# A change to a kernel

A Trainium2 kernel in Tile. Each change is traced through the code before it is run; then its result is given, and at the end why.

## The reference

~~~python
import numpy as np
def setup_inputs():
    B, S, D = 8, 8192, 512
    return {
        "x": np.random.randn(B, S, D).astype(np.float32),
        "lengths": np.random.randint(16, S, size=(B,)).astype(np.int64),
        "w": np.random.randn(D, D).astype(np.float32),
    }
def reference(x, lengths, w):
    B, S, D = x.shape
    pos = np.arange(S)[None, :, None]
    mask = (pos < lengths[:, None, None]).astype(np.float32)
    masked = x * mask
    cs = np.cumsum(masked, axis=1)
    midpoints = (lengths // 2).clip(0)
    b_idx = np.arange(B)
    mid_features = cs[b_idx, midpoints, :]
    return np.matmul(mid_features[:, None, :], w).squeeze(1).astype(np.float32)
import numpy as _np_drawn
_drawn = setup_inputs
def setup_inputs():
    _np_drawn.random.seed(118111574)
    return _drawn()
~~~

## The kernel

This version passes the check below.

~~~python
from contextlib import ExitStack
import concourse.bass as bass
import concourse.tile as tile
from concourse import mybir
from concourse._compat import with_exitstack
F32 = mybir.dt.float32
I32 = mybir.dt.int32
ALU = mybir.AluOpType
AX = mybir.AxisListType
P = 128
@with_exitstack
def kernel_body(
    ctx: ExitStack,
    tc: tile.TileContext,
    x: bass.AP,
    lengths: bass.AP,
    w: bass.AP,
    out: bass.AP,
):
    nc = tc.nc
    ctx.enter_context(nc.allow_non_contiguous_dma(reason="lengths"))
    ctx.enter_context(nc.allow_low_precision(reason="whole numbers below 2**24"))
    B, S, D = x.shape
    U = 16
    KC = D // P
    R = 2
    UB = S // U
    TOP, HEAD = 64, 256
    FRONT = B * (HEAD - TOP) // P
    PARTS = 2
    BU = B * TOP // P // PARTS
    HU = HEAD // U
    C = -(-B * (S // 2 // U + 1 - HU) // P)
    FAR = 1 << 17
    IDLE = 4
    HALF = 2
    UH = U // HALF
    xu = x.rearrange("b (q u) d -> (b q) (u d)", u=U)
    xh = x.rearrange("b (q u) d -> (b q) (u d)", u=UH)
    lens_words = lengths.tensor.reshape([B]).bitcast(I32).ap().rearrange("(o t) -> o t", o=1)
    ctx.enter_context(tc.tile_critical(no_gpsimd_drain=True))
    def sb(name, shape, dt=F32):
        return ctx.enter_context(nc.sbuf_tensor(name, shape, dt))
    def ps(name, shape):
        return ctx.enter_context(nc.psum_tensor(name, shape, F32))
    def sem(name):
        return tc.alloc_semaphore(name)
    xt = sb("xt", [P, R, U * D])
    xl = sb("xl", [P, U * D])
    wt = sb("wt", [P, KC, D])
    lens = sb("lens", [1, 2 * B], I32)
    xb = sb("xb", [P, PARTS, BU * D])
    none = sb("none", [1, B])
    l16 = sb("l16", [1, B], I32)
    l2 = sb("l2", [1, B], I32)
    mm_ = sb("mm_", [1, B])
    row = sb("row", [1, 2 * (B + 1)])
    row2 = sb("row2", [1, 2 * B + 1])
    up_i = sb("up_i", [1, 1], I32)
    count = sb("count", [1, 1], I32)
    zero = sb("zero", [1, D], mybir.dt.bfloat16)
    ones = sb("ones", [1, P])
    p4 = sb("p4", [P, 1], I32)
    at_i = sb("at_i", [P, C], I32)
    v_i = sb("v_i", [P, C * U], I32)
    r_i = sb("r_i", [P, FRONT + PARTS * BU, B], I32)
    h_f = sb("h_f", [P, B], I32)
    off = sb("off", [P, B])
    r_f = sb("r_f", [P, FRONT + PARTS * BU, B])
    v_f = sb("v_f", [P, C * U])
    z = sb("z", [P, C, B + 2])
    ge = sb("ge", [P, C, B + 1])
    idx = sb("idx", [P, C], I32)
    early = sb("early", [P, C, U, B])
    wc = sb("wc", [P, C, U * B])
    wr = sb("wr", [P, R * U * B])
    now = sb("now", [P, R], I32)
    at_l = sb("at_l", [P, HALF])
    ge_l = sb("ge_l", [P, HALF, B + 1])
    z_l = sb("z_l", [P, HALF, B + 1])
    sum_l = sb("sum_l", [P, HALF])
    idx_l = sb("idx_l", [P, HALF], I32)
    v_l = sb("v_l", [P, HALF, UH])
    early_l = sb("early_l", [P, HALF, UH, B])
    wl = sb("wl", [P, U, B])
    wb = sb("wb", [P, PARTS * BU, B])
    pick_i = sb("pick_i", [P, KC, B], I32)
    pick = sb("pick", [P, KC, B])
    fold = sb("fold", [P, B])
    s_sb = sb("s_sb", [P, D])
    c_sb = sb("c_sb", [P, P])
    mf_sb = sb("mf_sb", [P, KC, B])
    o_sb = sb("o_sb", [P, D // 2])
    s_ps = ps("s_ps", [P, D])
    c_ps = ps("c_ps", [P, P])
    mf_ps = ps("mf_ps", [P, KC * B])
    o_ps = ps("o_ps", [P, P])
    bc_ps = ps("bc_ps", [P, D])
    b2_ps = ps("b2_ps", [P, D])
    idle_ps = ps("idle_ps", [P, D])
    s_full = [sem(f"full{k}") for k in range(R)]
    s_last = [sem(f"last{k}") for k in range(HALF)]
    s_back = [sem(f"back{k}") for k in range(PARTS)]
    s_w = [sem(f"w{k}") for k in range(3)]
    s_front, s_len, s_out, s_pool, s_dve, s_pe, s_done, s_wr, s_rdy, s_zero, s_act, s_now = (
        sem(n) for n in ("front", "len", "out", "pool", "dve", "pe", "done", "wr", "rdy", "zero", "act", "now"))
    END = "gather_end"
    HALVES = [slice(0, D // 2), slice(D // 2, D)]
    QUARTERS = [slice(0, D // 2, 2), slice(1, D // 2, 2), slice(2 * P, 3 * P), slice(3 * P, D)]
    W_AT = (0, 2, 3)
    def weights_of(s):
        return wr[:, s * U * B:(s + 1) * U * B]
    def ring(eng, name, left, body):
        for s in range(R):
            with nc.body(f"{name}_0_{s}", valid_engines=[eng.engine]):
                eng.br_cmp(left, s, f"{name}_1_{s}", f"{name}_end", "IS_GT")
            with nc.body(f"{name}_1_{s}", valid_engines=[eng.engine]):
                body(s)
                if s == R - 1:
                    eng.reg_sub(left, left, R)
                eng.br(f"{name}_0_{(s + 1) % R}")
    def sync(sp):
        left = sp.alloc_register("left_sp")
        full = sp.alloc_register("full_sp")
        have = sp.alloc_register("have_sp")
        sp.reg_mov(full, 16)
        sp.reg_mov(have, 1)
        sp.wait_ge(s_dve, marks["front"])
        sp.load(left, count[:])
        sp.reg_sub(left, left, 1)
        sp.wait_ge(s_zero, 1)
        sp.wait_ge(s_front, 16)
        sp.sem_inc(s_rdy, HALF)
        sp.br("sy_0_0")
        def relay(s):
            sp.wait_ge(s_wr, have)
            sp.wait_ge(s_full[s], full)
            sp.sem_inc(s_rdy, 1)
            sp.reg_add(have, have, 1)
            if s == R - 1:
                sp.reg_add(full, full, 16)
        ring(sp, "sy", left, relay)
        with nc.body("sy_end", valid_engines=[sp.engine]):
            sp.wait_ge(s_dve, marks["wl"])
            for h in range(HALF):
                sp.wait_ge(s_last[h], 16)
                sp.sem_inc(s_rdy, 1)
            sp.wait_ge(s_dve, marks["out"])
            store(sp, 0)
            sp.br(END)
    def scalar(act):
        act.memzero(xl[:, FRONT * D:]).then_inc(s_zero, 1)
        left = act.alloc_register("left_act")
        turn = act.alloc_register("turn_act")
        act.wait_ge(s_dve, marks["w"])
        for s in range(R):
            act.copy(out=weights_of(s), in_=wc[:, s]).then_inc(s_wr, 1)
        act.load(left, count[:])
        act.reg_sub(left, left, 1 + R)
        act.reg_mov(turn, 1)
        act.br("ac_0_0")
        def weigh(s):
            act.wait_ge(s_done, turn)
            c = act.snap(turn)
            act.copy(out=now[:, s:s + 1], in_=idx[:, bass.ds(c + (R - 1), 1)]).then_inc(s_now, 1)
            act.copy(out=weights_of(s),
                     in_=wc[:, bass.ds(c + (R - 1), 1)].rearrange("p c e -> p (c e)"),
                     ).then_inc(s_wr, 1)
            act.reg_add(turn, turn, 1)
        ring(act, "ac", left, weigh)
        with nc.body("ac_end", valid_engines=[act.engine]):
            act.wait_ge(s_pe, 7)
            for j in range(2):
                act.copy(out=o_sb[64:64 + B, j * P:(j + 1) * P],
                         in_=o_ps[64 + 32 * j:64 + 32 * j + B, :P]).then_inc(s_act, 1)
            act.wait_ge(s_act, 2)
            store(act, 1)
            act.br(END)
    def store(eng, g):
        eng.dma_start(out=out[:, HALVES[g]], in_=o_sb[64 * g:64 * g + B]).then_inc(s_out, 16)
    def gpsimd(pool):
        pool.iota(r_i[:, FRONT:], pattern=[[B * TOP // PARTS, PARTS], [B, BU], [-BU, B]], base=0,
                  channel_multiplier=BU).then_inc(s_pool, 1)
        pool.wait_ge(s_pool, 1)
        for k in range(4):
            pool.iota(at_i[32 * k:32 * k + 32], pattern=[[P, C]],
                      base=64 * (k % 2) + 8 * (k // 2) + 63 * 8 * k,
                      channel_multiplier=16).then_inc(s_pool, 1)
        pool.wait_ge(s_pool, 5)
        pool.iota(r_i[:, :FRONT], pattern=[[B, FRONT], [-FRONT, B]], base=B * TOP,
                  channel_multiplier=FRONT)
        pool.iota(pick_i[:], pattern=[[-32, KC], [-1, B]], base=0, channel_multiplier=1,
                  ).then_inc(s_pool, 1)
        def fetch(to, units, at, n, full):
            pool.indirect_dma_start(
                out=to, out_offset=None, in_=units,
                in_offset=bass.IndirectOffsetOnAxis(ap=at, axis=0),
                bounds_check=n - 1, oob_is_err=False).then_inc(full, 16)
        left = pool.alloc_register("left_pool")
        pool.wait_ge(s_dve, marks["count"])
        pool.load(left, count[:])
        pool.reg_sub(left, left, 1)
        pool.wait_ge(s_dve, marks["idx"])
        pool.br("gp_a_0")
        for c in range(R):
            with nc.body(f"gp_a_{c}", valid_engines=[pool.engine]):
                pool.br_cmp(left, c, f"gp_b_{c}", "gp_rows", "IS_GT")
            with nc.body(f"gp_b_{c}", valid_engines=[pool.engine]):
                fetch(xt[:, c], xu, idx[:, c:c + 1], B * UB, s_full[c])
                pool.br(f"gp_a_{c + 1}" if c + 1 < R else "gp_rows")
        with nc.body("gp_rows", valid_engines=[pool.engine]):
            pool.iota(v_i[:], pattern=[[P * U, C], [1, U]], base=HEAD, channel_multiplier=0,
                      ).then_inc(s_pool, 1)
            pool.reg_sub(left, left, R)
            pool.br("gp_0_0")
        def gather(s):
            pool.sem_inc(s_now, -1)._wait_ge(s_now, 1)
            fetch(xt[:, s], xu, now[:, s:s + 1], B * UB, s_full[s])
        ring(pool, "gp", left, gather)
        with nc.body("gp_end", valid_engines=[pool.engine]):
            pool.wait_ge(s_pe, 3)
            pool.wait_ge(s_dve, marks["idx_l"])
            for h in range(HALF):
                fetch(xl[:, h * UH * D:(h + 1) * UH * D], xh, idx_l[:, h:h + 1], B * S // UH,
                      s_last[h])
            for f in range(PARTS):
                rows = slice(f * TOP // PARTS, (f + 1) * TOP // PARTS)
                pool.dma_start(out=xb[:, f], in_=x[:, rows].rearrange(
                    "b (q u) d -> q b (u d)", u=BU)).then_inc(s_back[f], 16)
            pool.dma_start(out=wt[:, :2], in_=w[HALVES[0]].rearrange("(p k) d -> p k d", k=2),
                           ).then_inc(s_w[0], 16)
            for k in (2, 3):
                pool.dma_start(out=wt[:, k], in_=w[QUARTERS[k]]).then_inc(s_w[k - 1], 16)
            pool.drain()
            pool.wait_ge(s_out, 32)
            pool.br(END)
    marks = {}
    done = [0]
    def vector(dve):
        def step(do, *args, wait=True, **kw):
            if done[0] and wait:
                dve.wait_ge(s_dve, done[0])
            do(*args, **kw).then_inc(s_dve, 1)
            done[0] += 1
        def fill(t, value):
            step(dve.memset, t, float(value), wait=False)
        def mark(name):
            marks[name] = done[0]
        tt = dve.tensor_tensor
        ts = dve.tensor_scalar
        stt = dve.scalar_tensor_tensor
        fill(ones[:], 1)
        fill(zero[:], 0)
        fill(none[:], 0)
        fill(row[:, :1], 0)
        fill(row[:, B + 1:B + 2], HU)
        fill(row[:, 2 * B + 1:], FAR)
        mark("ones")
        dve.wait_ge(s_pool, 1)
        step(ts, out=p4[:], in0=r_i[:, FRONT, :1], scalar1=3, scalar2=None,
             op0=ALU.logical_shift_right)
        dve.wait_ge(s_pool, 5)
        step(stt, out=z[:, :, B + 1], in0=p4[:].to_broadcast((P, C)), scalar=-63.0, in1=at_i[:],
             op0=ALU.mult, op1=ALU.add)
        dve.wait_ge(s_len, 16)
        step(ts, out=l16[:], in0=lens[:, ::2], scalar1=5, scalar2=None,
             op0=ALU.logical_shift_right)
        step(stt, out=mm_[:], in0=l16[:], scalar=float(1 - HU), in1=none[:], op0=ALU.add,
             op1=ALU.max)
        step(dve.tensor_tensor_scan, out=row[:, 1:B + 1], data0=ones[:, :B], data1=mm_[:],
             initial=0.0, op0=ALU.mult, op1=ALU.add)
        step(ts, out=row[:, B + 2:2 * B + 1], in0=mm_[:, :B - 1], scalar1=-1.0, scalar2=float(UB),
             op0=ALU.mult, op1=ALU.add)
        mark("row")
        step(ts, out=up_i[:], in0=row[:, B:B + 1], scalar1=1.0, scalar2=float(P - 1), op0=ALU.max,
             op1=ALU.add)
        step(ts, out=count[:], in0=up_i[:], scalar1=7, scalar2=None, op0=ALU.logical_shift_right)
        mark("count")
        step(ts, out=l2[:], in0=lens[:, ::2], scalar1=1, scalar2=None, op0=ALU.logical_shift_right)
        step(stt, out=row2[:, :B], in0=l2[:], scalar=1.0, in1=lens[:, ::2], op0=ALU.add,
             op1=ALU.min)
        dve.wait_ge(s_pe, 1)
        def over(t, a, n):
            return t.unsqueeze(1).to_broadcast((P, a, n))
        starts, jumps = bc_ps[:, :B + 1], bc_ps[:, B + 1:2 * B + 2]
        step(tt, out=ge[:], in0=z[:, :, B + 1:].to_broadcast((P, C, B + 1)),
             in1=over(starts, C, B + 1), op=ALU.is_ge)
        step(tt, out=z[:, :, :B + 1], in0=ge[:], in1=over(jumps, C, B + 1), op=ALU.mult)
        step(dve.tensor_reduce, out=idx[:], in_=z[:], axis=AX.X, op=ALU.add)
        mark("idx")
        step(stt, out=row2[:, B:2 * B], in0=row[:, :B], scalar=float(U), in1=row2[:, :B],
             op0=ALU.mult, op1=ALU.add)
        step(ts, out=row2[:, 2 * B:], in0=count[:], scalar1=float(HALF * P),
             scalar2=float(-HALF * P), op0=ALU.mult, op1=ALU.add)
        mark("row2")
        fill(wl[:, FRONT:], 0)
        dve.wait_ge(s_pool, 6)
        step(ts, out=h_f[:], in0=r_i[:, FRONT], scalar1=BU * B - 1, scalar2=None,
             op0=ALU.bitwise_and)
        step(ts, out=off[:], in0=h_f[:], scalar1=0, scalar2=float(FAR), op0=ALU.not_equal,
             op1=ALU.mult)
        step(stt, out=r_f[:], in0=r_i[:], scalar=1.0 / B, in1=over(off[:], FRONT + PARTS * BU, B),
             op0=ALU.mult, op1=ALU.add)
        dve.wait_ge(s_pe, 2)
        rows, ends, base = b2_ps[:, :B], b2_ps[:, B:2 * B], b2_ps[:, 2 * B:2 * B + 1]
        step(tt, out=wl[:, :FRONT], in0=r_f[:, :FRONT], in1=over(rows, FRONT, B), op=ALU.is_lt)
        step(tt, out=wb[:], in0=r_f[:, FRONT:], in1=over(rows, PARTS * BU, B), op=ALU.is_lt,
             wait=False)
        mark("front")
        dve.wait_ge(s_pool, 7)
        step(stt, out=v_f[:], in0=z[:, 0, B + 1:].to_broadcast((P, C * U)), scalar=float(U),
             in1=v_i[:], op0=ALU.mult, op1=ALU.add)
        step(tt, out=early[:].rearrange("p c u b -> p (c u) b"),
             in0=v_f[:].unsqueeze(2).to_broadcast((P, C * U, B)), in1=over(ends, C * U, B),
             op=ALU.is_lt)
        step(tt, out=wc[:].rearrange("p c (u b) -> p c u b", b=B), in0=early[:],
             in1=ge[:, :, :B].unsqueeze(2).to_broadcast((P, C, U, B)), op=ALU.mult)
        mark("w")
        step(tt, out=at_l[:], in0=z[:, :HALF, B + 1], in1=base.to_broadcast((P, HALF)), op=ALU.add)
        step(stt, out=ge_l[:], in0=at_l[:].unsqueeze(2).to_broadcast((P, HALF, B + 1)),
             scalar=1.0 / HALF, in1=over(starts, HALF, B + 1), op0=ALU.mult, op1=ALU.is_ge)
        step(tt, out=z_l[:], in0=ge_l[:], in1=over(jumps, HALF, B + 1), op=ALU.mult)
        step(dve.tensor_reduce, out=sum_l[:], in_=z_l[:], axis=AX.X, op=ALU.add)
        step(stt, out=idx_l[:], in0=sum_l[:], scalar=float(HALF), in1=at_l[:], op0=ALU.mult,
             op1=ALU.add)
        mark("idx_l")
        step(stt, out=v_l[:], in0=at_l[:].unsqueeze(2).to_broadcast((P, HALF, UH)),
             scalar=float(UH), in1=over(v_i[:, :UH], HALF, UH), op0=ALU.mult, op1=ALU.add)
        step(tt, out=early_l[:].rearrange("p h u b -> p (h u) b"),
             in0=v_l[:].rearrange("p h u -> p (h u)").unsqueeze(2).to_broadcast((P, U, B)),
             in1=over(ends, U, B), op=ALU.is_lt)
        step(ts, out=pick[:], in0=pick_i[:], scalar1=0, scalar2=None, op0=ALU.is_equal)
        step(dve.tensor_reduce, out=fold[:], in_=pick[:].rearrange("p k b -> p b k"), axis=AX.X,
             op=ALU.add)
        dve.wait_ge(s_pe, 3)
        step(tt, out=wl[:].rearrange("p (h u) b -> p h u b", h=HALF), in0=early_l[:],
             in1=ge_l[:, :, :B].unsqueeze(2).to_broadcast((P, HALF, UH, B)), op=ALU.mult)
        mark("wl")
        dve.wait_ge(s_pe, 4)
        for at in HALVES:
            step(dve.tensor_copy, out=s_sb[:, at], in_=s_ps[:, at])
        mark("s")
        dve.wait_ge(s_pe, 5)
        step(dve.tensor_copy, out=c_sb[:], in_=c_ps[:])
        mark("c")
        dve.wait_ge(s_pe, 6)
        step(dve.tensor_copy, out=mf_sb[:].rearrange("p k m -> p (k m)"), in_=mf_ps[:])
        mark("mf")
        dve.wait_ge(s_pe, 7)
        for j in range(2):
            step(dve.tensor_copy, out=o_sb[:B, j * P:(j + 1) * P], in_=o_ps[32 * j:32 * j + B, :P],
                 wait=False)
        mark("out")
        dve.br(END)
    def tensor(pe):
        def add(to, j, weights, rows):
            return pe.matmul(to[32 * j:32 * j + weights.shape[1], :rows.shape[1]], lhsT=weights,
                             rhs=rows, start=False, stop=False, skip_group_check=True,
                             tile_position=(0, 32 * j))
        def clear(to, width):
            pe.matmul(to[:, :width], lhsT=zero[:, :P], rhs=zero[:, :width], start=True, stop=False,
                      skip_group_check=True)
        with nc.body("pe_0", valid_engines=[pe.engine]):
            pe.wait_ge(s_dve, marks["ones"])
            for name, to, of in (("row", bc_ps, row), ("row2", b2_ps, row2)):
                pe.wait_ge(s_dve, marks[name])
                pe.matmul(to[:, :of.shape[1]], lhsT=ones[:], rhs=of[:], start=True, stop=True,
                          ).then_inc(s_pe, 1)
                if name == "row":
                    for at, width in ((s_ps, D), (o_ps, P), (c_ps, P), (mf_ps, KC * B)):
                        clear(at, width)
            pe.load(left, count[:])
            pe.reg_sub(left, left, 1)
            pe.br("pe_end")
        def idle():
            for _ in range(IDLE):
                pe.matmul(idle_ps[:B], lhsT=r_f[:, 0], rhs=ge[:, 0, :1].to_broadcast((P, D)),
                          start=True, stop=True, skip_group_check=True)
        def slabs(weights, rows, n):
            for u in range(n):
                mm = add(s_ps, u % 4, weights[:, u * B:(u + 1) * B], rows[:, u * D:(u + 1) * D])
            return mm
        def taken():
            return pe.sem_inc(s_rdy, -1)._wait_ge(s_rdy, 1)
        with nc.body("pe_end", valid_engines=[pe.engine]):
            for h in range(HALF):
                taken()
                mm = slabs(wl[:, h * UH:(h + 1) * UH].rearrange("p u b -> p (u b)"),
                           xl[:, h * UH * D:(h + 1) * UH * D], UH)
            mm.then_inc(s_pe, 1)
            pe.br_cmp(turn, 0, "pe_tail", "pe_first", "IS_GT")
        with nc.body("pe_first", valid_engines=[pe.engine]):
            pe.reg_mov(turn, 1)
            pe.br("pe_0_0")
        for s in range(R):
            with nc.body(f"pe_0_{s}", valid_engines=[pe.engine]):
                idle()
                pe.br_cmp(left, s, f"pe_1_{s}", "pe_end", "IS_GT")
            with nc.body(f"pe_1_{s}", valid_engines=[pe.engine]):
                taken()
                slabs(weights_of(s), xt[:, s], U).then_inc(s_done, 1)
                if s == R - 1:
                    pe.reg_sub(left, left, R)
                pe.br(f"pe_0_{(s + 1) % R}")
        with nc.body("pe_tail", valid_engines=[pe.engine]):
            def back(f):
                pe.wait_ge(s_back[f], 16)
                for u in range(BU):
                    for j, cols in enumerate(QUARTERS):
                        mm = add(c_ps, j, wb[:, f * BU + u],
                                 xb[:, f, u * D + cols.start:u * D + cols.stop:cols.step])
                if f == PARTS - 1:
                    mm.then_inc(s_pe, 1)
            back(0)
            for k, at in enumerate(QUARTERS):
                if k == 2:
                    back(1)
                if k in (0, 2):
                    pe.wait_ge(s_dve, marks["s"] - 1 + k // 2)
                pe.matmul(mf_ps[:, B * k:B * (k + 1)], lhsT=s_sb[:, at], rhs=fold[:], start=False,
                          stop=False, skip_group_check=True)
            pe.wait_ge(s_dve, marks["c"])
            pe.matmul(mf_ps[:], lhsT=c_sb[:], rhs=pick[:].rearrange(
                "p k m -> p (k m)"), start=False, stop=True, skip_group_check=True,
                ).then_inc(s_pe, 1)
            pe.wait_ge(s_dve, marks["mf"])
            for k in range(KC):
                if k in W_AT:
                    pe.wait_ge(s_w[W_AT.index(k)], 16)
                for j in range(4):
                    mm = add(o_ps, j, mf_sb[:, k], wt[:, k, j * P:(j + 1) * P])
            mm.then_inc(s_pe, 1)
            pe.br_cmp(begin, 0, "pe_0", END, "IS_GT")
    programs = [(nc.vector, vector, "dv"), (nc.sync, sync, "sy"), (nc.scalar, scalar, "ac"),
                (nc.gpsimd, gpsimd, "gp")]
    nc.sync.dma_start(out=xl[:, :FRONT * D], in_=x[:, TOP:HEAD].rearrange(
        "b (q u) d -> q b (u d)", u=FRONT)).then_inc(s_front, 16)
    nc.scalar.dma_start(out=lens[:], in_=lens_words).then_inc(s_len, 16)
    begin, left, turn = (nc.tensor.alloc_register(f"{n}_pe") for n in ("begin", "left", "turn"))
    for reg in (begin, left, turn):
        nc.tensor.reg_mov(reg, 0)
    nc.tensor.br_cmp(begin, 0, "pe_end", "pe_0", "IS_GT")
    for eng, program, name in programs:
        eng.br(f"{name}_0")
    for eng, program, name in programs:
        with nc.body(f"{name}_0", valid_engines=[eng.engine]):
            program(eng)
    tensor(nc.tensor)
    nc.switch_bb(END)
_INS = ['x', 'lengths', 'w']
_OUTS = [((8, 512), 'float32')]
def kernel(**inputs):
    import numpy as _np
    import concourse.bacc as _bacc
    import concourse.tile as _tile
    from concourse import mybir as _mybir
    from concourse.bass_utils import run_bass_kernel_spmd as _run
    nc = _bacc.Bacc("TRN2", target_bir_lowering=False, num_devices=1)
    arrays, args = {}, []
    for name in _INS:
        a = _np.ascontiguousarray(inputs[name])
        if a.dtype.kind in "iu":
            a = a.astype(_np.int64)
        arrays[f"in_{name}_dram"] = a
        args.append(nc.dram_tensor(f"in_{name}_dram", a.shape, _mybir.dt.from_np(a.dtype), kind="ExternalInput").ap())
    for i, (shape, dtype) in enumerate(_OUTS):
        dt = _mybir.dt.from_np(_np.dtype(dtype))
        args.append(nc.dram_tensor(f"out_{i}_dram", shape, dt, kind="ExternalOutput").ap())
    with _tile.TileContext(nc) as tc:
        kernel_body(tc, *args)
    r = _run(nc, [arrays], core_ids=[0])
    got = tuple(r.results[0][f"out_{i}_dram"] for i in range(len(_OUTS)))
    return got[0]
~~~

## The check

Each version is built for the chip and then run in the instruction-level simulator with its race detector on. The run must end, and the outputs must be finite and agree with the reference within bounds. A version can fail by a data race, a semaphore race, a deadlock, NaN or inf, wrong values, a read of memory that it has not written, or a refusal by the build. The simulator fills memory that was never written with NaN and refuses most reads of bytes that still belong to an earlier tile. Tile gives a tile its slot at its first write; tiles of one tag take their slots in the order in which the code first writes them, while other ready work may be reordered; a deadlock over slots is found when the kernel is built.

## Change 1, to the kernel above

~~~diff
--- before.py
+++ after.py
@@ -21,22 +21,19 @@
     ctx.enter_context(nc.allow_non_contiguous_dma(reason="lengths"))
     ctx.enter_context(nc.allow_low_precision(reason="whole numbers below 2**24"))
     B, S, D = x.shape
-    U = 16
+    U = 8
     KC = D // P
-    R = 2
+    R = 3
     UB = S // U
     TOP, HEAD = 64, 256
-    FRONT = B * (HEAD - TOP) // P
     PARTS = 2
-    BU = B * TOP // P // PARTS
+    FB = B // PARTS
+    FU, BU = FB * (HEAD - TOP) // P, FB * TOP // P
     HU = HEAD // U
     C = -(-B * (S // 2 // U + 1 - HU) // P)
     FAR = 1 << 17
-    IDLE = 4
-    HALF = 2
-    UH = U // HALF
+    IDLE = 2
     xu = x.rearrange("b (q u) d -> (b q) (u d)", u=U)
-    xh = x.rearrange("b (q u) d -> (b q) (u d)", u=UH)
     lens_words = lengths.tensor.reshape([B]).bitcast(I32).ap().rearrange("(o t) -> o t", o=1)
     ctx.enter_context(tc.tile_critical(no_gpsimd_drain=True))
     def sb(name, shape, dt=F32):
@@ -46,7 +43,6 @@
     def sem(name):
         return tc.alloc_semaphore(name)
     xt = sb("xt", [P, R, U * D])
-    xl = sb("xl", [P, U * D])
     wt = sb("wt", [P, KC, D])
     lens = sb("lens", [1, 2 * B], I32)
     xb = sb("xb", [P, PARTS, BU * D])
@@ -55,7 +51,7 @@
     l2 = sb("l2", [1, B], I32)
     mm_ = sb("mm_", [1, B])
     row = sb("row", [1, 2 * (B + 1)])
-    row2 = sb("row2", [1, 2 * B + 1])
+    row2 = sb("row2", [1, 2 * B])
     up_i = sb("up_i", [1, 1], I32)
     count = sb("count", [1, 1], I32)
     zero = sb("zero", [1, D], mybir.dt.bfloat16)
@@ -63,53 +59,45 @@
     p4 = sb("p4", [P, 1], I32)
     at_i = sb("at_i", [P, C], I32)
     v_i = sb("v_i", [P, C * U], I32)
-    r_i = sb("r_i", [P, FRONT + PARTS * BU, B], I32)
-    h_f = sb("h_f", [P, B], I32)
-    off = sb("off", [P, B])
-    r_f = sb("r_f", [P, FRONT + PARTS * BU, B])
+    r_i = sb("r_i", [P, FU + BU, FB], I32)
+    h_f = sb("h_f", [P, FB], I32)
+    off = sb("off", [P, FB])
+    r_f = sb("r_f", [P, FU + BU, FB])
     v_f = sb("v_f", [P, C * U])
     z = sb("z", [P, C, B + 2])
     ge = sb("ge", [P, C, B + 1])
     idx = sb("idx", [P, C], I32)
     early = sb("early", [P, C, U, B])
     wc = sb("wc", [P, C, U * B])
-    wr = sb("wr", [P, R * U * B])
+    ww = sb("ww", [P, (R * U + PARTS * BU) * B])
     now = sb("now", [P, R], I32)
-    at_l = sb("at_l", [P, HALF])
-    ge_l = sb("ge_l", [P, HALF, B + 1])
-    z_l = sb("z_l", [P, HALF, B + 1])
-    sum_l = sb("sum_l", [P, HALF])
-    idx_l = sb("idx_l", [P, HALF], I32)
-    v_l = sb("v_l", [P, HALF, UH])
-    early_l = sb("early_l", [P, HALF, UH, B])
-    wl = sb("wl", [P, U, B])
-    wb = sb("wb", [P, PARTS * BU, B])
-    pick_i = sb("pick_i", [P, KC, B], I32)
-    pick = sb("pick", [P, KC, B])
+    told_i = sb("told_i", [1, 1], I32)
+    fold_i = sb("fold_i", [P, B], I32)
+    fold_m = sb("fold_m", [P, B], I32)
     fold = sb("fold", [P, B])
     s_sb = sb("s_sb", [P, D])
-    c_sb = sb("c_sb", [P, P])
     mf_sb = sb("mf_sb", [P, KC, B])
     o_sb = sb("o_sb", [P, D // 2])
     s_ps = ps("s_ps", [P, D])
-    c_ps = ps("c_ps", [P, P])
     mf_ps = ps("mf_ps", [P, KC * B])
     o_ps = ps("o_ps", [P, P])
     bc_ps = ps("bc_ps", [P, D])
     b2_ps = ps("b2_ps", [P, D])
     idle_ps = ps("idle_ps", [P, D])
     s_full = [sem(f"full{k}") for k in range(R)]
-    s_last = [sem(f"last{k}") for k in range(HALF)]
     s_back = [sem(f"back{k}") for k in range(PARTS)]
     s_w = [sem(f"w{k}") for k in range(3)]
-    s_front, s_len, s_out, s_pool, s_dve, s_pe, s_done, s_wr, s_rdy, s_zero, s_act, s_now = (
-        sem(n) for n in ("front", "len", "out", "pool", "dve", "pe", "done", "wr", "rdy", "zero", "act", "now"))
+    s_front = [sem(f"front{k}") for k in range(PARTS)]
+    s_len, s_out, s_pool, s_dve, s_pe, s_done, s_wr, s_rdy, s_act, s_now, s_two, s_zero = (
+        sem(n) for n in ("len", "out", "pool", "dve", "pe", "done", "wr", "rdy", "act", "now", "two", "zero"))
     END = "gather_end"
     HALVES = [slice(0, D // 2), slice(D // 2, D)]
     QUARTERS = [slice(0, D // 2, 2), slice(1, D // 2, 2), slice(2 * P, 3 * P), slice(3 * P, D)]
     W_AT = (0, 2, 3)
     def weights_of(s):
-        return wr[:, s * U * B:(s + 1) * U * B]
+        return ww[:, s * U * B:(s + 1) * U * B]
+    def weights_by_rows(at, n):
+        return ww[:, at * B:(at + n) * B].rearrange("p (u b) -> p u b", b=B)
     def ring(eng, name, left, body):
         for s in range(R):
             with nc.body(f"{name}_0_{s}", valid_engines=[eng.engine]):
@@ -127,10 +115,10 @@
         sp.reg_mov(have, 1)
         sp.wait_ge(s_dve, marks["front"])
         sp.load(left, count[:])
-        sp.reg_sub(left, left, 1)
         sp.wait_ge(s_zero, 1)
-        sp.wait_ge(s_front, 16)
-        sp.sem_inc(s_rdy, HALF)
+        for f in range(PARTS):
+            sp.wait_ge(s_front[f], 16)
+            sp.sem_inc(s_rdy, 1)
         sp.br("sy_0_0")
         def relay(s):
             sp.wait_ge(s_wr, have)
@@ -141,56 +129,57 @@
                 sp.reg_add(full, full, 16)
         ring(sp, "sy", left, relay)
         with nc.body("sy_end", valid_engines=[sp.engine]):
-            sp.wait_ge(s_dve, marks["wl"])
-            for h in range(HALF):
-                sp.wait_ge(s_last[h], 16)
-                sp.sem_inc(s_rdy, 1)
             sp.wait_ge(s_dve, marks["out"])
             store(sp, 0)
             sp.br(END)
     def scalar(act):
-        act.memzero(xl[:, FRONT * D:]).then_inc(s_zero, 1)
+        act.memzero(xt[:, 1:, FU * D:]).then_inc(s_zero, 1)
         left = act.alloc_register("left_act")
         turn = act.alloc_register("turn_act")
-        act.wait_ge(s_dve, marks["w"])
+        act.load(left, count[:])._wait_ge(s_dve, marks["count"])
+        act.reg_sub(left, left, R)
+        act.reg_mov(turn, R)
+        act.wait_ge(s_dve, marks["w0"])
         for s in range(R):
+            if s > 0:
+                act.wait_ge(s_done, s)
             act.copy(out=weights_of(s), in_=wc[:, s]).then_inc(s_wr, 1)
-        act.load(left, count[:])
-        act.reg_sub(left, left, 1 + R)
-        act.reg_mov(turn, 1)
+        act.wait_ge(s_dve, marks["table"])
         act.br("ac_0_0")
         def weigh(s):
             act.wait_ge(s_done, turn)
             c = act.snap(turn)
-            act.copy(out=now[:, s:s + 1], in_=idx[:, bass.ds(c + (R - 1), 1)]).then_inc(s_now, 1)
-            act.copy(out=weights_of(s),
-                     in_=wc[:, bass.ds(c + (R - 1), 1)].rearrange("p c e -> p (c e)"),
+            act.copy(out=now[:, s:s + 1], in_=idx[:, bass.ds(c, 1)]).then_inc(s_now, 1)
+            act.wait_ge(s_dve, marks["w"])
+            act.copy(out=weights_of(s), in_=wc[:, bass.ds(c, 1)].rearrange("p c e -> p (c e)"),
                      ).then_inc(s_wr, 1)
             act.reg_add(turn, turn, 1)
         ring(act, "ac", left, weigh)
         with nc.body("ac_end", valid_engines=[act.engine]):
-            act.wait_ge(s_pe, 7)
+            act.wait_ge(s_pe, 3)
+            act.copy(out=s_sb[:, HALVES[1]], in_=s_ps[:, HALVES[1]]).then_inc(s_act, 1)
+            act.wait_ge(s_pe, 5)
             for j in range(2):
                 act.copy(out=o_sb[64:64 + B, j * P:(j + 1) * P],
                          in_=o_ps[64 + 32 * j:64 + 32 * j + B, :P]).then_inc(s_act, 1)
-            act.wait_ge(s_act, 2)
+            act.wait_ge(s_act, 3)
             store(act, 1)
             act.br(END)
     def store(eng, g):
         eng.dma_start(out=out[:, HALVES[g]], in_=o_sb[64 * g:64 * g + B]).then_inc(s_out, 16)
     def gpsimd(pool):
-        pool.iota(r_i[:, FRONT:], pattern=[[B * TOP // PARTS, PARTS], [B, BU], [-BU, B]], base=0,
-                  channel_multiplier=BU).then_inc(s_pool, 1)
+        pool.iota(v_i[:], pattern=[[P * U, C], [1, U]], base=HEAD, channel_multiplier=0)
+        pool.iota(r_i[:, FU:], pattern=[[2, BU], [-(BU // 2), FB]], base=0,
+                  channel_multiplier=BU // 2).then_inc(s_pool, 1)
         pool.wait_ge(s_pool, 1)
         for k in range(4):
             pool.iota(at_i[32 * k:32 * k + 32], pattern=[[P, C]],
                       base=64 * (k % 2) + 8 * (k // 2) + 63 * 8 * k,
                       channel_multiplier=16).then_inc(s_pool, 1)
         pool.wait_ge(s_pool, 5)
-        pool.iota(r_i[:, :FRONT], pattern=[[B, FRONT], [-FRONT, B]], base=B * TOP,
-                  channel_multiplier=FRONT)
-        pool.iota(pick_i[:], pattern=[[-32, KC], [-1, B]], base=0, channel_multiplier=1,
-                  ).then_inc(s_pool, 1)
+        pool.iota(r_i[:, :FU], pattern=[[2, FU], [-(FU // 2), FB]], base=2 * TOP,
+                  channel_multiplier=FU // 2)
+        pool.iota(fold_i[:], pattern=[[-1, B]], base=P, channel_multiplier=1).then_inc(s_pool, 1)
         def fetch(to, units, at, n, full):
             pool.indirect_dma_start(
                 out=to, out_offset=None, in_=units,
@@ -199,33 +188,29 @@
         left = pool.alloc_register("left_pool")
         pool.wait_ge(s_dve, marks["count"])
         pool.load(left, count[:])
-        pool.reg_sub(left, left, 1)
         pool.wait_ge(s_dve, marks["idx"])
-        pool.br("gp_a_0")
+        pool.br("gp_b_0")
         for c in range(R):
-            with nc.body(f"gp_a_{c}", valid_engines=[pool.engine]):
-                pool.br_cmp(left, c, f"gp_b_{c}", "gp_rows", "IS_GT")
+            if c > 0:
+                with nc.body(f"gp_a_{c}", valid_engines=[pool.engine]):
+                    pool.br_cmp(left, c, f"gp_b_{c}", "gp_end", "IS_GT")
             with nc.body(f"gp_b_{c}", valid_engines=[pool.engine]):
-                fetch(xt[:, c], xu, idx[:, c:c + 1], B * UB, s_full[c])
-                pool.br(f"gp_a_{c + 1}" if c + 1 < R else "gp_rows")
-        with nc.body("gp_rows", valid_engines=[pool.engine]):
-            pool.iota(v_i[:], pattern=[[P * U, C], [1, U]], base=HEAD, channel_multiplier=0,
-                      ).then_inc(s_pool, 1)
-            pool.reg_sub(left, left, R)
-            pool.br("gp_0_0")
+                if c > 0:
+                    pool.wait_ge(s_done, c)
+                fetch(xt[:, c], xu, now[:, c:c + 1], B * UB, s_full[c])
+                if c == R - 1:
+                    pool.iota(told_i[:], pattern=[[0, 1]], base=0, channel_multiplier=0,
+                              ).then_inc(s_two, 1)
+                    pool.reg_sub(left, left, R)
+                pool.br(f"gp_a_{c + 1}" if c + 1 < R else "gp_0_0")
         def gather(s):
             pool.sem_inc(s_now, -1)._wait_ge(s_now, 1)
             fetch(xt[:, s], xu, now[:, s:s + 1], B * UB, s_full[s])
         ring(pool, "gp", left, gather)
         with nc.body("gp_end", valid_engines=[pool.engine]):
-            pool.wait_ge(s_pe, 3)
-            pool.wait_ge(s_dve, marks["idx_l"])
-            for h in range(HALF):
-                fetch(xl[:, h * UH * D:(h + 1) * UH * D], xh, idx_l[:, h:h + 1], B * S // UH,
-                      s_last[h])
+            pool.sem_inc(s_two, 1)
             for f in range(PARTS):
-                rows = slice(f * TOP // PARTS, (f + 1) * TOP // PARTS)
-                pool.dma_start(out=xb[:, f], in_=x[:, rows].rearrange(
+                pool.dma_start(out=xb[:, f], in_=x[FB * f:FB * (f + 1), :TOP].rearrange(
                     "b (q u) d -> q b (u d)", u=BU)).then_inc(s_back[f], 16)
             pool.dma_start(out=wt[:, :2], in_=w[HALVES[0]].rearrange("(p k) d -> p k d", k=2),
                            ).then_inc(s_w[0], 16)
@@ -256,14 +241,8 @@
         fill(row[:, B + 1:B + 2], HU)
         fill(row[:, 2 * B + 1:], FAR)
         mark("ones")
-        dve.wait_ge(s_pool, 1)
-        step(ts, out=p4[:], in0=r_i[:, FRONT, :1], scalar1=3, scalar2=None,
-             op0=ALU.logical_shift_right)
-        dve.wait_ge(s_pool, 5)
-        step(stt, out=z[:, :, B + 1], in0=p4[:].to_broadcast((P, C)), scalar=-63.0, in1=at_i[:],
-             op0=ALU.mult, op1=ALU.add)
         dve.wait_ge(s_len, 16)
-        step(ts, out=l16[:], in0=lens[:, ::2], scalar1=5, scalar2=None,
+        step(ts, out=l16[:], in0=lens[:, ::2], scalar1=4, scalar2=None,
              op0=ALU.logical_shift_right)
         step(stt, out=mm_[:], in0=l16[:], scalar=float(1 - HU), in1=none[:], op0=ALU.add,
              op1=ALU.max)
@@ -272,81 +251,77 @@
         step(ts, out=row[:, B + 2:2 * B + 1], in0=mm_[:, :B - 1], scalar1=-1.0, scalar2=float(UB),
              op0=ALU.mult, op1=ALU.add)
         mark("row")
+        dve.wait_ge(s_pool, 1)
+        step(ts, out=p4[:], in0=r_i[:, FU, :1], scalar1=2, scalar2=None,
+             op0=ALU.logical_shift_right)
+        dve.wait_ge(s_pool, 5)
+        step(stt, out=z[:, :, 0], in0=p4[:].to_broadcast((P, C)), scalar=-63.0, in1=at_i[:],
+             op0=ALU.mult, op1=ALU.add)
         step(ts, out=up_i[:], in0=row[:, B:B + 1], scalar1=1.0, scalar2=float(P - 1), op0=ALU.max,
              op1=ALU.add)
         step(ts, out=count[:], in0=up_i[:], scalar1=7, scalar2=None, op0=ALU.logical_shift_right)
         mark("count")
-        step(ts, out=l2[:], in0=lens[:, ::2], scalar1=1, scalar2=None, op0=ALU.logical_shift_right)
-        step(stt, out=row2[:, :B], in0=l2[:], scalar=1.0, in1=lens[:, ::2], op0=ALU.add,
-             op1=ALU.min)
         dve.wait_ge(s_pe, 1)
         def over(t, a, n):
             return t.unsqueeze(1).to_broadcast((P, a, n))
         starts, jumps = bc_ps[:, :B + 1], bc_ps[:, B + 1:2 * B + 2]
-        step(tt, out=ge[:], in0=z[:, :, B + 1:].to_broadcast((P, C, B + 1)),
-             in1=over(starts, C, B + 1), op=ALU.is_ge)
-        step(tt, out=z[:, :, :B + 1], in0=ge[:], in1=over(jumps, C, B + 1), op=ALU.mult)
-        step(dve.tensor_reduce, out=idx[:], in_=z[:], axis=AX.X, op=ALU.add)
+        def table(to, a, e, k):
+            n = e - a
+            step(tt, out=ge[:, a:e], in0=z[:, a:e, :1].to_broadcast((P, n, B + 1)),
+                 in1=over(starts, n, B + 1), op=ALU.is_ge)
+            step(tt, out=z[:, a:e, 1:], in0=ge[:, a:e], in1=over(jumps, n, B + 1), op=ALU.mult)
+            step(dve.tensor_reduce, out=to, in_=z[:, a:e, :k], axis=AX.X, op=ALU.add)
+        table(now[:], 0, R, B + 1)
         mark("idx")
+        step(ts, out=l2[:], in0=lens[:, ::2], scalar1=1, scalar2=None, op0=ALU.logical_shift_right)
+        step(stt, out=row2[:, :B], in0=l2[:], scalar=1.0, in1=lens[:, ::2], op0=ALU.add,
+             op1=ALU.min)
         step(stt, out=row2[:, B:2 * B], in0=row[:, :B], scalar=float(U), in1=row2[:, :B],
              op0=ALU.mult, op1=ALU.add)
-        step(ts, out=row2[:, 2 * B:], in0=count[:], scalar1=float(HALF * P),
-             scalar2=float(-HALF * P), op0=ALU.mult, op1=ALU.add)
         mark("row2")
-        fill(wl[:, FRONT:], 0)
+        fill(ww[:], 0)
         dve.wait_ge(s_pool, 6)
-        step(ts, out=h_f[:], in0=r_i[:, FRONT], scalar1=BU * B - 1, scalar2=None,
-             op0=ALU.bitwise_and)
+        step(ts, out=h_f[:], in0=r_i[:, FU], scalar1=FB - 1, scalar2=None, op0=ALU.bitwise_and)
         step(ts, out=off[:], in0=h_f[:], scalar1=0, scalar2=float(FAR), op0=ALU.not_equal,
              op1=ALU.mult)
-        step(stt, out=r_f[:], in0=r_i[:], scalar=1.0 / B, in1=over(off[:], FRONT + PARTS * BU, B),
+        step(stt, out=r_f[:], in0=r_i[:], scalar=0.5, in1=over(off[:], FU + BU, FB),
              op0=ALU.mult, op1=ALU.add)
         dve.wait_ge(s_pe, 2)
-        rows, ends, base = b2_ps[:, :B], b2_ps[:, B:2 * B], b2_ps[:, 2 * B:2 * B + 1]
-        step(tt, out=wl[:, :FRONT], in0=r_f[:, :FRONT], in1=over(rows, FRONT, B), op=ALU.is_lt)
-        step(tt, out=wb[:], in0=r_f[:, FRONT:], in1=over(rows, PARTS * BU, B), op=ALU.is_lt,
-             wait=False)
+        rows, ends = b2_ps[:, :B], b2_ps[:, B:2 * B]
+        def static(at, n, f, u):
+            mine = slice(FB * f, FB * (f + 1))
+            step(tt, out=weights_by_rows(at, n)[:, :, mine], in0=r_f[:, u:u + n],
+                 in1=over(rows[:, mine], n, FB), op=ALU.is_lt, wait=(at == U))
+        for f in range(PARTS):
+            static((f + 1) * U, FU, f, 0)
+        for f in range(PARTS):
+            static(R * U + f * BU, BU, f, FU)
         mark("front")
-        dve.wait_ge(s_pool, 7)
-        step(stt, out=v_f[:], in0=z[:, 0, B + 1:].to_broadcast((P, C * U)), scalar=float(U),
+        step(stt, out=v_f[:], in0=z[:, 0, :1].to_broadcast((P, C * U)), scalar=float(U),
              in1=v_i[:], op0=ALU.mult, op1=ALU.add)
-        step(tt, out=early[:].rearrange("p c u b -> p (c u) b"),
-             in0=v_f[:].unsqueeze(2).to_broadcast((P, C * U, B)), in1=over(ends, C * U, B),
-             op=ALU.is_lt)
-        step(tt, out=wc[:].rearrange("p c (u b) -> p c u b", b=B), in0=early[:],
-             in1=ge[:, :, :B].unsqueeze(2).to_broadcast((P, C, U, B)), op=ALU.mult)
+        def weights(a, e):
+            n = e - a
+            step(tt, out=early[:, a:e].rearrange("p c u b -> p (c u) b"),
+                 in0=v_f[:, a * U:e * U].unsqueeze(2).to_broadcast((P, n * U, B)),
+                 in1=over(ends, n * U, B), op=ALU.is_lt)
+            step(tt, out=wc[:, a:e].rearrange("p c (u b) -> p c u b", b=B), in0=early[:, a:e],
+                 in1=ge[:, a:e, :B].unsqueeze(2).to_broadcast((P, n, U, B)), op=ALU.mult)
+        weights(0, R)
+        mark("w0")
+        table(idx[:, R:], R, C, B + 2)
+        mark("table")
+        step(ts, out=fold_m[:], in0=fold_i[:], scalar1=31, scalar2=None, op0=ALU.bitwise_and)
+        step(ts, out=fold[:], in0=fold_m[:], scalar1=0, scalar2=None, op0=ALU.is_equal)
+        dve.wait_ge(s_two, 1)
+        weights(R, C)
         mark("w")
-        step(tt, out=at_l[:], in0=z[:, :HALF, B + 1], in1=base.to_broadcast((P, HALF)), op=ALU.add)
-        step(stt, out=ge_l[:], in0=at_l[:].unsqueeze(2).to_broadcast((P, HALF, B + 1)),
-             scalar=1.0 / HALF, in1=over(starts, HALF, B + 1), op0=ALU.mult, op1=ALU.is_ge)
-        step(tt, out=z_l[:], in0=ge_l[:], in1=over(jumps, HALF, B + 1), op=ALU.mult)
-        step(dve.tensor_reduce, out=sum_l[:], in_=z_l[:], axis=AX.X, op=ALU.add)
-        step(stt, out=idx_l[:], in0=sum_l[:], scalar=float(HALF), in1=at_l[:], op0=ALU.mult,
-             op1=ALU.add)
-        mark("idx_l")
-        step(stt, out=v_l[:], in0=at_l[:].unsqueeze(2).to_broadcast((P, HALF, UH)),
-             scalar=float(UH), in1=over(v_i[:, :UH], HALF, UH), op0=ALU.mult, op1=ALU.add)
-        step(tt, out=early_l[:].rearrange("p h u b -> p (h u) b"),
-             in0=v_l[:].rearrange("p h u -> p (h u)").unsqueeze(2).to_broadcast((P, U, B)),
-             in1=over(ends, U, B), op=ALU.is_lt)
-        step(ts, out=pick[:], in0=pick_i[:], scalar1=0, scalar2=None, op0=ALU.is_equal)
-        step(dve.tensor_reduce, out=fold[:], in_=pick[:].rearrange("p k b -> p b k"), axis=AX.X,
-             op=ALU.add)
         dve.wait_ge(s_pe, 3)
-        step(tt, out=wl[:].rearrange("p (h u) b -> p h u b", h=HALF), in0=early_l[:],
-             in1=ge_l[:, :, :B].unsqueeze(2).to_broadcast((P, HALF, UH, B)), op=ALU.mult)
-        mark("wl")
+        step(dve.tensor_copy, out=s_sb[:, HALVES[0]], in_=s_ps[:, HALVES[0]])
+        mark("s")
         dve.wait_ge(s_pe, 4)
-        for at in HALVES:
-            step(dve.tensor_copy, out=s_sb[:, at], in_=s_ps[:, at])
-        mark("s")
-        dve.wait_ge(s_pe, 5)
-        step(dve.tensor_copy, out=c_sb[:], in_=c_ps[:])
-        mark("c")
-        dve.wait_ge(s_pe, 6)
         step(dve.tensor_copy, out=mf_sb[:].rearrange("p k m -> p (k m)"), in_=mf_ps[:])
         mark("mf")
-        dve.wait_ge(s_pe, 7)
+        dve.wait_ge(s_pe, 5)
         for j in range(2):
             step(dve.tensor_copy, out=o_sb[:B, j * P:(j + 1) * P], in_=o_ps[32 * j:32 * j + B, :P],
                  wait=False)
@@ -360,6 +335,14 @@
         def clear(to, width):
             pe.matmul(to[:, :width], lhsT=zero[:, :P], rhs=zero[:, :width], start=True, stop=False,
                       skip_group_check=True)
+        def idle():
+            for _ in range(IDLE):
+                pe.matmul(idle_ps[:FB], lhsT=r_f[:, 0, :], rhs=ge[:, 0, :1].to_broadcast((P, D)),
+                          start=True, stop=True, skip_group_check=True)
+        def slabs(weights, rows, n):
+            for u in range(n):
+                mm = add(s_ps, u % 4, weights[:, u * B:(u + 1) * B], rows[:, u * D:(u + 1) * D])
+            return mm
         with nc.body("pe_0", valid_engines=[pe.engine]):
             pe.wait_ge(s_dve, marks["ones"])
             for name, to, of in (("row", bc_ps, row), ("row2", b2_ps, row2)):
@@ -367,79 +350,56 @@
                 pe.matmul(to[:, :of.shape[1]], lhsT=ones[:], rhs=of[:], start=True, stop=True,
                           ).then_inc(s_pe, 1)
                 if name == "row":
-                    for at, width in ((s_ps, D), (o_ps, P), (c_ps, P), (mf_ps, KC * B)):
+                    for at, width in ((s_ps, D), (mf_ps, KC * B)):
                         clear(at, width)
             pe.load(left, count[:])
-            pe.reg_sub(left, left, 1)
-            pe.br("pe_end")
-        def idle():
-            for _ in range(IDLE):
-                pe.matmul(idle_ps[:B], lhsT=r_f[:, 0], rhs=ge[:, 0, :1].to_broadcast((P, D)),
-                          start=True, stop=True, skip_group_check=True)
-        def slabs(weights, rows, n):
-            for u in range(n):
-                mm = add(s_ps, u % 4, weights[:, u * B:(u + 1) * B], rows[:, u * D:(u + 1) * D])
-            return mm
-        def taken():
-            return pe.sem_inc(s_rdy, -1)._wait_ge(s_rdy, 1)
-        with nc.body("pe_end", valid_engines=[pe.engine]):
-            for h in range(HALF):
-                taken()
-                mm = slabs(wl[:, h * UH:(h + 1) * UH].rearrange("p u b -> p (u b)"),
-                           xl[:, h * UH * D:(h + 1) * UH * D], UH)
-            mm.then_inc(s_pe, 1)
-            pe.br_cmp(turn, 0, "pe_tail", "pe_first", "IS_GT")
-        with nc.body("pe_first", valid_engines=[pe.engine]):
-            pe.reg_mov(turn, 1)
-            pe.br("pe_0_0")
+            pe.reg_add(left, left, R)
+            pe.br("pe_3_1")
         for s in range(R):
             with nc.body(f"pe_0_{s}", valid_engines=[pe.engine]):
+                pe.br_cmp(left, s + 1, f"pe_1_{s}", f"pe_2_{s}", "IS_GT")
+            with nc.body(f"pe_1_{s}", valid_engines=[pe.engine]):
                 idle()
-                pe.br_cmp(left, s, f"pe_1_{s}", "pe_end", "IS_GT")
-            with nc.body(f"pe_1_{s}", valid_engines=[pe.engine]):
-                taken()
+                pe.br(f"pe_2_{s}")
+            with nc.body(f"pe_2_{s}", valid_engines=[pe.engine]):
+                pe.br_cmp(left, s, f"pe_3_{s}", "pe_end", "IS_GT")
+            with nc.body(f"pe_3_{s}", valid_engines=[pe.engine]):
+                pe.sem_inc(s_rdy, -1)._wait_ge(s_rdy, 1)
                 slabs(weights_of(s), xt[:, s], U).then_inc(s_done, 1)
                 if s == R - 1:
                     pe.reg_sub(left, left, R)
                 pe.br(f"pe_0_{(s + 1) % R}")
-        with nc.body("pe_tail", valid_engines=[pe.engine]):
-            def back(f):
+        with nc.body("pe_end", valid_engines=[pe.engine]):
+            for f in range(PARTS):
                 pe.wait_ge(s_back[f], 16)
-                for u in range(BU):
-                    for j, cols in enumerate(QUARTERS):
-                        mm = add(c_ps, j, wb[:, f * BU + u],
-                                 xb[:, f, u * D + cols.start:u * D + cols.stop:cols.step])
-                if f == PARTS - 1:
-                    mm.then_inc(s_pe, 1)
-            back(0)
+                at = (R * U + f * BU) * B
+                mm = slabs(ww[:, at:at + BU * B], xb[:, f], BU)
+            mm.then_inc(s_pe, 1)
             for k, at in enumerate(QUARTERS):
+                if k == 0:
+                    pe.wait_ge(s_dve, marks["s"])
                 if k == 2:
-                    back(1)
-                if k in (0, 2):
-                    pe.wait_ge(s_dve, marks["s"] - 1 + k // 2)
-                pe.matmul(mf_ps[:, B * k:B * (k + 1)], lhsT=s_sb[:, at], rhs=fold[:], start=False,
-                          stop=False, skip_group_check=True)
-            pe.wait_ge(s_dve, marks["c"])
-            pe.matmul(mf_ps[:], lhsT=c_sb[:], rhs=pick[:].rearrange(
-                "p k m -> p (k m)"), start=False, stop=True, skip_group_check=True,
-                ).then_inc(s_pe, 1)
+                    pe.wait_ge(s_act, 1)
+                mm = pe.matmul(mf_ps[:, B * k:B * (k + 1)], lhsT=s_sb[:, at], rhs=fold[:],
+                               start=False, stop=(k == KC - 1), skip_group_check=True)
+            mm.then_inc(s_pe, 1)
             pe.wait_ge(s_dve, marks["mf"])
+            clear(o_ps, P)
             for k in range(KC):
                 if k in W_AT:
                     pe.wait_ge(s_w[W_AT.index(k)], 16)
                 for j in range(4):
                     mm = add(o_ps, j, mf_sb[:, k], wt[:, k, j * P:(j + 1) * P])
             mm.then_inc(s_pe, 1)
-            pe.br_cmp(begin, 0, "pe_0", END, "IS_GT")
+            pe.br(END)
     programs = [(nc.vector, vector, "dv"), (nc.sync, sync, "sy"), (nc.scalar, scalar, "ac"),
                 (nc.gpsimd, gpsimd, "gp")]
-    nc.sync.dma_start(out=xl[:, :FRONT * D], in_=x[:, TOP:HEAD].rearrange(
-        "b (q u) d -> q b (u d)", u=FRONT)).then_inc(s_front, 16)
+    for f in range(PARTS):
+        nc.sync.dma_start(out=xt[:, f + 1, :FU * D], in_=x[FB * f:FB * (f + 1), TOP:HEAD].rearrange(
+            "b (q u) d -> q b (u d)", u=FU)).then_inc(s_front[f], 16)
     nc.scalar.dma_start(out=lens[:], in_=lens_words).then_inc(s_len, 16)
-    begin, left, turn = (nc.tensor.alloc_register(f"{n}_pe") for n in ("begin", "left", "turn"))
-    for reg in (begin, left, turn):
-        nc.tensor.reg_mov(reg, 0)
-    nc.tensor.br_cmp(begin, 0, "pe_end", "pe_0", "IS_GT")
+    left = nc.tensor.alloc_register("left_pe")
+    nc.tensor.br("pe_0")
     for eng, program, name in programs:
         eng.br(f"{name}_0")
     for eng, program, name in programs:
~~~

### Trace

1. The diff, hunk by hunk.
- Constants: U=8, R=3, UB=1024, FB=4, FU=4·192/128=6, BU=4·64/128=2, HU=32, C=ceil(8·481/128)=31.
- Buffers: `xl`, `wl`, `wb`, `wr`, `c_sb`, `c_ps`, `pick` and the `_l` tables go. `ww` [P, 224], `told_i`, `fold_i`, `fold_m` come.
- Semaphores: `s_last` goes; `s_front` becomes two; `s_two` is new.
- `sync`: one `s_rdy` increment per front part; `left=count`.
- `scalar`: zeroes `xt[:, 1:, FU*D:]`, waits on `s_done` for slots 1 and 2, `turn` starts at 3, and newly copies `s_ps[:, HALVES[1]]`.
- `gpsimd`: new iotas; the first three fetches read `now`; two increments of `s_two`.
- `vector`: tables split into 0:R and R:C; static weights go into `ww`; it copies only `s_ps[:, HALVES[0]]`.
- `tensor`: enters at `pe_3_1`; back rows add into `s_ps`; `clear(o_ps, P)` moves late; `s_pe` ends at 5.
- Top level: front DMAs land in `xt[:, f + 1, :FU*D]`.

2. Space. `xt` is 3·8·512·4 = 48 KiB against 64 KiB plus `xl` before. PSUM drops from seven tensors to six. Both shrink.

3. Do the index tables still describe the data?
- `r_i[:, FU, 0]` = p, and `>> 2` gives p>>2, equal to the old 2p>>3, so the `-63` fold is unchanged.
- Partition p = 4q+b'. `h_f` = (p−b)&3 is zero only for b=b'.
- Back rows: 0.5·(p+2u−b) = 2q+u, the row of `u=BU`.
- Front rows: 0.5·(128+3p+2u−3b) = 64+6q+u, the row of `u=FU` from TOP.
- `mm_` = max((len>>4)−31, 0). Rows needed are at most (len>>1)+1 ≤ 8·(len>>4)+8 = 256+8·mm, so the units cover them, and a unit of a later batch fails `v_f < ends`.
- `fold` = ((128+p−b)&31 == 0) picks partitions 32j+b, where `add` writes.
The arithmetic agrees with the reference.

4. Is unwritten memory read?
- `xt[:, 0]` is first written by fetch 0. `table(now[:], 0, R, B + 1)` reduces `z[..., :9]`, leaving out the FAR column, so the indices stay within 8192 units and all 128 partitions are filled.
- Later chunks use k=10; skipped partitions keep finite old data under zero weight.
- `xt[:, 1:]` columns 0:3072 come from the DMAs, 3072:4096 from `memzero`.
- `fill(ww[:], 0)` covers slabs 6 and 7 and the other four batch columns; the next `step` waits for it.
- `idx[:, :3]` is never written, but `ds(c, 1)` starts at c=3.
No such read turns up.

5. The ring by hand, count=N.
- PE: `left`=N+3. Slot 1 gives `s_done`=1, slot 2 gives 2, `left` becomes N. Chunk c then runs in slot c%3 and gives `s_done`=c+3.
- Pool: `pool.wait_ge(s_done, c)` precedes fetch 1 and fetch 2, so the front data is consumed before it is overwritten.
- ACT: `act.wait_ge(s_done, s)` guards `weights_of(1)` and `(2)` likewise. `weigh` with turn=3 waits `s_done`≥3, which is chunk 0 done, then writes `now[:, 0]` and `weights_of(0)` for chunk 3. Turn 7 waits for chunk 4 and refills slot 1. The last turn is N−1 ≤ 30.
- SP relays N chunks: `s_wr`≥c+1 and `s_full[c%3]`≥16·(c//3+1). `s_rdy` receives 2+N increments and PE takes 2+N.
- The increment sits on the last matmul of a slab group; the Trainium skill, "TensorE: Matmul & The Clock Gate", states that matmuls end in program order.
The counts meet, and no cycle forms: `marks["w"]` needs `s_two`, which needs only `s_done`≥2.

6. Can two increments meet `dve.wait_ge(s_two, 1)`? One comes from the `told_i` iota after fetch 2, the other from `pool.sem_inc(s_two, 1)` in `gp_end`. With lengths drawn from 16 to 8192, N is about 8·225/128 ≈ 14. For N≥5, `gather(1)` needs the second `s_now`. ACT issues that after `act.wait_ge(s_dve, marks["w"])` in the first `weigh`, which is after the DVE wait has passed. The `gp_end` increment therefore follows the wait, unless the seed gives N below 5.

7. `v_i` now has no increment of its own. The Trainium skill, "GPSIMD Engine Reference", says each core finishes its share of one instruction before the next, and an instruction completes when all eight cores are done. It warns only of Pool reads across cores. The reader here is DVE, behind `s_pool` waits 1, 5 and 6, all on later iotas. That covers it.

8. The tail on `s_pe`: 1 and 2 for the broadcasts, 3 after the back slabs, 4 after `mf_ps`, 5 after `o_ps`. PE waits `marks["s"]` before quarters 0 and 1 (`s_sb` columns 0:256) and `s_act`≥1 before quarters 2 and 3 (256:512). Later `s_act` increments need `s_pe`≥5, so only the first can meet that wait. `clear(o_ps, P)` precedes the adds on the same engine. The SBUF side is ordered.

9. The two evacuations of `s_ps`. DVE runs `dve.wait_ge(s_pe, 3)` then `tensor_copy(out=s_sb[:, HALVES[0]], in_=s_ps[:, HALVES[0]])`. ACT runs `act.wait_ge(s_pe, 3)` then `act.copy(out=s_sb[:, HALVES[1]], in_=s_ps[:, HALVES[1]])`.
- `s_ps` is [128, 512] fp32, 2 KiB per partition, one bank's size and written by 512-column matmuls, so both halves lie in one bank. Both reads span all four quadrants.
- Does anything order them? ACT's last `s_dve` wait is `marks["w"]`, which precedes the DVE copy. DVE never waits on `s_act`. The same increment releases both.
- The Trainium skill, "PSUM — Partial Sum Buffer", states that two engines on one bank and quadrant collide, ScalarE read against VectorE read included, even at disjoint columns.
- The code lies inside `tile_critical` with raw tensors and hand-written semaphores, so only the printed waits order it. Before the change DVE alone read both halves.
- The `o_ps` split differs: DVE reads partitions 0 and 32 onward, ACT 64 and 96 onward, separate quadrants.
The `s_ps` pair is an unordered two-engine access to one bank.

10. Operands. The ACT copy from PSUM to SBUF in fp32 is legal. Each `static` op has one PSUM input. `idle_ps[:FB]` matches `r_f[:, 0, :]` with four columns, and PE reaches it after `marks["front"]` through `s_rdy`; `ge[:, 0]` is not rewritten by the second `table`. What `act.load(...)` returns for `._wait_ge` is not in the printed lines.

11. Weighing. Values, coverage and ring counts hold. The `s_two` doubt depends on an unlikely small N. The missing order between the DVE and ACT reads of the `s_ps` bank exists on every schedule and is met at `s_pe`=3. The forecast is a PSUM bank conflict reported as a data race; a pass would need the detector to ignore two reads at disjoint columns.

Verdict before the run: it fails with a data race (chance of passing: 17 in 100).

### Result

The version failed with a data race.

~~~text
PsumBankConflict: PSUM bank conflict (core 0): DVE READ(s_ps) and the earlier Activation READ(s_ps) both use PSUM bank 0, partitions 0-31, and nothing orders them: the earlier instruction is Activation instruction #26 and engine DVE is only synchronized with Activation instructions through #25.
Prior Instruction I-222 : ACT TensorCopy wait:S[pe]>=3 out=[dt.float32@s_sb_set+256:[[512, 128], [1, 256]]] in=[dt.float32@s_ps_set+256:[[512, 128], [1, 256]]]  update:S[act]++1
Current Instruction I-140 : DVE TensorCopy wait:S[dve]>=38 out=[dt.float32@s_sb_set:[[512, 128], [1, 256]]] in=[dt.float32@s_ps_set:[[512, 128], [1, 256]]]  update:S[dve]++1
~~~

## Trying a fix

Step 9 found this fault: DVE instruction I-140, the `HALVES[0]` read, and Activation instruction I-222, the `HALVES[1]` read, share PSUM bank 0, and `S[pe]>=3` releases both. ACT must also wait for `marks["s"]`. That keeps the new engine split, and PE already waits for both copies.

~~~diff
--- before.py
+++ after.py
@@ -158,4 +158,5 @@
         with nc.body("ac_end", valid_engines=[act.engine]):
             act.wait_ge(s_pe, 3)
+            act.wait_ge(s_dve, marks["s"])
             act.copy(out=s_sb[:, HALVES[1]], in_=s_ps[:, HALVES[1]]).then_inc(s_act, 1)
             act.wait_ge(s_pe, 5)
~~~

The DVE copy raises `s_dve` to `marks["s"]` before the ACT copy may read the bank. The next DVE increment, for `mf_sb`, needs `s_pe` at 4, which needs `s_act` at 1, so no uncounted increment can meet the new wait and no cycle forms. `marks` is filled because the vector program is built first. The `o_ps` reads stay in separate quadrants. What remains is a hidden fault in the projection tail or in the values; neither shows in the code. Chance of passing: 90 in 100.

The patched version passed the check.

The run confirms that the added `s_dve` wait orders the two `s_ps` reads for the detector and that the outputs agree; the patched version was not run on a chip. The patch cures the fault and keeps the copy on ACT, but gives up the overlap of the two copies. A split by partition, as `o_ps` has, would be another place to mend. No hunk of the change is proven alone.

## Why change 1 failed

The rule is the one that step 9 takes from the page on PSUM: two engines on one bank and 32-partition quadrant collide, read against read and at disjoint columns too, while different quadrants of a bank run clean. Before the change both halves of `s_ps` were copied in DVE's own program, so no second engine read that bank. A chip would go wrong where the copies overlap in time: that page reports an error status and mostly wrong read data (not run).

The trace in hindsight. Step 9 decided it. The failing run settles step 11's doubt: the detector does report reads at disjoint columns. Step 10 left the return of `act.load(...)` to unprinted lines; the build accepted `._wait_ge`. The second doubt, step 6's two increments of `s_two`, stands unchanged in the patched version; its count of about 14 was an estimate from the length range, the count for this seed is not printed, and no run shown is known to have a count below 5. The untouched `v_i` order of step 7 and the ring of step 5 also passed, in the simulator only.

To carry over. When a PSUM evacuation is divided between ScalarE and VectorE under hand-written semaphores, compute the bank and the 32-partition quadrants of each read: a column split inside one 2 KiB bank needs a wait between the engines, a split by quadrant does not. After changing the split or the order, recheck which copies each consumer of the SBUF tile must wait for.
